# A change to a kernel

A Trainium2 kernel in Tile for eight cores. Each change is traced through the code before it is run; then its result is given, and at the end why.

## The inputs

From the reference program:

~~~python
D_MODEL = 1024
BATCH = 1
SEQ = 256
DEPTH = 2
CTX_LEN = 256
GRID_W = 64
NORM_EPS = 1e-6
N_BRANCHES = 3
GLA_HEADS = 4
GLA_DK = D_MODEL // (2 * GLA_HEADS)
GLA_DV = D_MODEL // GLA_HEADS
GLA_QK = GLA_HEADS * GLA_DK
GLA_V = GLA_HEADS * GLA_DV
GLA_RANK = 16
GLA_TEMP = 16.0
GLA_CHUNK = 64
HEAD_DIM = 128
ATT_Q_HEADS = D_MODEL // HEAD_DIM
ATT_KV_HEADS = ATT_Q_HEADS // 4
ATT_GROUP = ATT_Q_HEADS // ATT_KV_HEADS
ATT_Q = ATT_Q_HEADS * HEAD_DIM
ATT_KV = ATT_KV_HEADS * HEAD_DIM
ROPE_THETA = 10000.0
Q_BLOCK = 128
LRU_WIDTH = D_MODEL
LRU_BLOCKS = 8
LRU_BW = LRU_WIDTH // LRU_BLOCKS
LRU_C = 8.0
LRU_CONV = 4
LRU_CONV_LEFT = 2
D_FF = 2816
FFN_CONV = 3
FFN_CONV_LEFT = 1
IN_SPLITS = (GLA_QK, GLA_QK, GLA_V, GLA_V, GLA_RANK, GLA_RANK,
             ATT_Q, ATT_KV, ATT_KV, LRU_WIDTH, LRU_WIDTH, N_BRANCHES * D_MODEL)
D_IN = 2 * GLA_QK + 2 * GLA_V + 2 * GLA_RANK + ATT_Q + 2 * ATT_KV + 2 * LRU_WIDTH + N_BRANCHES * D_MODEL
~~~

## The kernel

This version passes the check below. Parts that the changes do not touch are left out, as marked.

~~~python
import math
import ml_dtypes
import numpy as np
import concourse.bass as bass
from concourse import mybir
BF = mybir.dt.bfloat16
F32 = mybir.dt.float32
U8 = mybir.dt.uint8
ALU = mybir.AluOpType
AF = mybir.ActivationFunctionType
ET = mybir.EngineType
AX = mybir.AxisListType
ALL = ("core_a", "core_b", "hbm")
G8 = [list(range(8))]
D = 1024
EPS = 1e-6
MTS = (128, 128, 96)
NF, NB = 13, 16
# ... lines 19 to 36 left out
    ident = np.eye(128, dtype=np.float32).astype(bf)
    d = np.arange(128)
    axis, half, j = d // 64, (d % 64) // 32, d % 32
# ... lines 40 to 43 left out
    rope = np.concatenate([np.cos(ang), np.sin(ang)], axis=1).astype(bf)
    rot = np.zeros((128, 128), np.float32)
# ... lines 46 to 55 left out
    hs = ((p[:, None] // 32 == p[None, :] // 32) & (p[:, None] % 16 == p[None, :] % 16)).astype(np.float32)
    return hs, ident, rope, rot.astype(bf), np.concatenate([mf, mb], axis=1)
def kernel(tc, ins, outs):
    nc = tc.nc
    V, S, P, PE, SP = nc.vector, nc.scalar, nc.gpsimd, nc.tensor, nc.sync
# ... lines 61 to 69 left out
    with es:
        cst = es.enter_context(tc.sbuf_pool(name="cst", bufs=1))
        wp = es.enter_context(tc.sbuf_pool(name="wp", bufs=1))
        ap_ = es.enter_context(tc.sbuf_pool(name="act", bufs=1))
        tmp = es.enter_context(tc.sbuf_pool(name="tmp", bufs=1))
        sm = es.enter_context(tc.sbuf_pool(name="sm", bufs=3))
        ps = es.enter_context(tc.psum_pool(name="ps", bufs=8))
        def ft(name):
            return tmp.tile([128, 512], F32, name=name, tag="F", bufs=NF)
        def bt(name):
            return tmp.tile([128, 512], BF, name=name, tag="B", bufs=NB)
        def bank(dt=F32, shape=None, name="pst"):
            return ps.tile(shape or [128, 512], dt, name=name, tag="bank")
        xin = bt("xin")
        prow = cst.tile([92, 128], BF, name="prow")
        ident = cst.tile([128, 128], BF, name="ident")
        pida = S.partition_id()
        for t_ in range(2):
            for h_ in range(2):
                for q_, n_, p_, src in ((SP, 0, pid, "x"), (S, 64, pida, "ctx")):
                    xo = q_.snap(128 * t_ + 16 * p_)
# ... lines 91 to 113 stand in the diff
            "aq": 3104 + 128 * pid, "ak": 4128 + 128 * (pid // 4), "ly": 5664 + 128 * pid, "r": 2048 + 128 * pid,
            "g0": 6688 + 128 * pid, "g1": 7712 + 128 * pid, "g2": 8736 + 128 * pid,
        }
        win, wbr, wout, wup, wdn = {}, {}, {}, {}, {}
        snapped = {}
        def load_seg(l, n_, hold=None):
            w_ = {"lr": 32, "vv": 384}.get(n_, 128)
            t = wp.tile([128, 8, w_], BF, name="w_" + n_)
            win[l, n_] = t
            hold_(t[0:1, 0, 0:1], hold)
            for j, m_ in enumerate(("v0", "v1", "av") if n_ == "vv" else (n_,)):
                if m_ not in snapped:
                    snapped[m_] = offs[m_] if isinstance(offs[m_], int) else SP.snap(offs[m_])
                cw = min(w_, 128)
                SP.dma_start(
                    out=t[:, :, 128 * j:128 * j + cw],
                    in_=ins["w_in"][l, :, bass.ds(snapped[m_], cw)].rearrange("(k p) c -> p k c", p=128),
                )
        def load_br(l, hold=None):
# ... lines 133 to 138 left out
            t = wp.tile([128, D], BF, name="wout")
# ... lines 140 to 142 left out
        def load_up(l, hold=None):
            t = wp.tile([128, 8, 2, 352], BF, name="wup")
            wup[l] = t
            hold_(t[0:1, 0, 0, 0:1], hold)
            for gv in range(2):
                SP.dma_start(
                    out=t[:, :, gv, :],
                    in_=ins["ffn_w_up"][l, :, bass.ds(up_off + 2816 * gv, 352)].rearrange("(k p) c -> p k c", p=128),
                )
        def load_dn(l):
            t = wp.tile([128, 3, D], BF, name="wdn")
# ... lines 154 to 162 stand in the diff
            (10, 18, ins["lru_b_gates"].rearrange("l d g p -> (l d g) p")),
            (18, 22, ins["lru_lambda"].rearrange("l d p -> (l d) p")),
            (22, 26, ins["gla_b_decay"].rearrange("l d p -> (l d) p")),
            (8, 10, ins["lru_conv_b"][:, :]),
            (26, 28, ins["gla_norm_g"][:, :]),
# ... lines 168 to 178 stand in the diff
        V.memset(zeros[:], 0.0)
        atf = cst.tile([128, 512], BF, name="atf")
        atb = cst.tile([128, 512], BF, name="atb")
        V.memset(atf[:], 0.0)
# ... lines 183 to 191 stand in the diff
        V.memset(epsc[:, 2:3], 1e-18)
        V.memset(epsc[:, 3:4], -math.log(4.0))
        X = cst.tile([128, 512], F32, name="X")
        def allgather(dst, src, pattern, n=16):
            with tc.collective(replica_groups=G8, shared_outs=[dst], sems=1) as c:
                (r,) = c.sems
                c.remote_dma_broadcast_einops(dst, src, remote_sem=r, repeat=pattern)
                c.wait_inc(r, n, acquire=[dst])
        def alltoall(dst, src, pattern, n=16):
            with tc.collective(replica_groups=G8, shared_outs=[dst], sems=1) as c:
                (r,) = c.sems
                c.remote_dma_broadcast_einops(dst, src, remote_sem=r, rearrange=pattern)
                c.wait_inc(r, n, acquire=[dst])
        tset = lambda n_: S.preload_act_table_set(n_)
        SET_A, SET_B, SET_S, SET_C = "natural_log_exp_and_others", "exp_and_others", "softplus", "silu_and_others"
        def act(out, in_, f, **kw):
            return S.activation(out, in_, f, **kw)
        def row_rstd(ss, n, scale):
            p_ = bank(name="p_hs")
            PE.matmul(p_[0:n, 0:1], hsum[0:n, 0:n], ss, start=True, stop=True)
            u = sm.tile([128, 1], F32, name="rs_u")
            act(u[0:n, :], p_[0:n, 0:1], AF.Ln, scale=scale, bias=epsc[0:n, 0:1])
# ... lines 214 to 222 stand in the diff
            r = row_rstd(ss[0:n, :], n, 1.0 / 1024.0)
            xh = bt("xh")
            V.tensor_scalar(xh[0:n, :], src, r, None, ALU.mult)
            pt = bank(BF, [128, 4, 128], name="psT")
# ... lines 227 to 245 stand in the diff
            for k in range(8):
# ... lines 247 to 261 stand in the diff
        V.tensor_copy(par[:], p_par[:])
        bada = lambda l: par[:, 16 + 6 * l:22 + 6 * l]
        gain = lambda l, g: par[:, 28 + 32 * l + 8 * g:36 + 32 * l + 8 * g]
        ec = sm.tile([128, 16], F32, name="ec")
# ... lines 266 to 273 left out
        def mod_part(l):
            p_ = bank(F32, [128, 6, 2], name="psmod")
            mine = sm.tile([128, 6, 2], F32, name="mm", bufs=1)
            for j in range(6):
                for k in range(8):
                    PE.matmul(p_[:, j, :], wada[l][:, k, 128 * j:128 * j + 128], silc[:, k, :], start=(k == 0), stop=(k == 7))
            V.tensor_tensor(mine[:], p_[:], bada(l).unsqueeze(2).broadcast_to([128, 6, 2]), ALU.add)
            m = cst.tile([128, 8, 12], F32, name="mods", bufs=2)
            return m, mine
        def mod_view(m):
            return m[:].rearrange("p r f -> p (r f)").rearrange("p (v k s) -> p v k s", v=6, k=8)
# ... lines 285 to 288 left out
        def row_vec(m, j, l, g, fac, name):
# ... lines 290 to 293 left out
                V.tensor_copy(be[:, :, j_], bv[:, :, j_ // 2].rearrange("p (h k) -> p k h", h=2).unsqueeze(3).broadcast_to([128, 4, 2, 16]))
            p_ = bank(name="p_bv")
            for k in range(4):
                PE.matmul(p_[:, 128 * k:128 * k + 128], be[:, k].rearrange("p j h a -> p (j h a)"), ident[:], start=True, stop=True)
# ... lines 298 to 316 stand in the diff
                    SP.dma_start(out=wg[:, l], in_=ins["lru_w_gates"][l, :, :, 0].rearrange("d g i j -> i (d g) j"))
        rot = cst.tile([128, 128], BF, name="rot")
        rope = cst.tile([128, 2, 256], BF, name="rope")
        mask = cst.tile([128, 2, 512], U8, name="mask")
        SP.dma_start(out=mask[:], in_=d_mask[:, :].rearrange("p (a b) -> p a b", a=2))
        SP.dma_start(out=rot[:], in_=d_rot[:, :])
        SP.dma_start(out=rope[:], in_=d_rope[:, :].rearrange("p (a b) -> p a b", a=2))
# ... lines 324 to 327 left out
        SP.dma_start(out=frow[0:6], in_=fsl(ins["ffn_conv_w"].rearrange("l t c -> (l t) c")))
        SP.dma_start(out=frow[6:8], in_=fsl(ins["ffn_conv_b"]))
# ... lines 330 to 336 left out
        qn_g = lambda l: lpar[:, 28 + l:29 + l]
# ... lines 338 to 343 left out
        gkn = cst.tile([128, 2], F32, name="gkn")
# ... lines 345 to 351 left out
        V.tensor_scalar(ncoef[:], lsp[:], 4.0, None, ALU.mult)
        cdiag = cst.tile([128, 2, 4, 128], BF, name="cdiag")
        def make_cdiag(l):
            for k in range(4):
# ... lines 356 to 362 stand in the diff
                for m in range(3):
                    w_ = MTS[m]
                    PE.transpose(p_f[0:w_, 3 * gv + m, :], frow[:, gv, 128 * m:128 * m + w_], ident[0:8, 0:8])
# ... lines 366 to 388 stand in the diff
            nt = 512 - t0
            hN = modulated(hin, A1, S1)
            if l == 1:
                load_br(1, hN[0:1, 7, 0:1])
                load_out(1)
                load_up(1)
# ... lines 395 to 412 stand in the diff
                PE.matmul(p_z[:], wdec[:, l, dd, :], lr, start=True, stop=True)
                sp_ = ft("sp%d" % dd)
                act(sp_[:], p_z[:], AF.Softplus, scale=-1.0, bias=nbd[:, l, dd:dd + 1])
                sps.append(sp_)
            tset(SET_B)
            c0t = ft("cumf")
            V.tensor_tensor_scan(c0t[:], sps[0][:], zeros[:], 0.0, ALU.add, ALU.add)
# ... lines 420 to 426 stand in the diff
                PE.matmul(p_xc[:].rearrange("p (s t) -> p s t", s=2), cdiag[:, l, k, :], xpad[:, :, k:k + 256], start=(k == 0), stop=(k == 3))
            xc = bt("xc")
            act(xc[:], p_xc[:], AF.Identity, bias=conv_b(l))
            p_k = proj("k")
            tg = {}
            for dd in range(2):
                for g in range(2):
                    p_g = bank(name="p_gate")
                    PE.matmul(p_g[:], wg[:, l, 2 * dd + g, :], xc[:], start=True, stop=True)
# ... lines 436 to 442 stand in the diff
            db = ft("db")
            mids_f = c0t[:].rearrange("p (n t) -> p n t", n=4)[:, :, 63:64]
            mids_b = c1t[:, 0:512].rearrange("p (n t) -> p n t", n=4)[:, :, 64:65]
            midsub(df, c0t[:], mids_f.broadcast_to([128, 4, 128]))
# ... lines 447 to 464 left out
            qd, ki = [], []
            for dd in range(2):
                k_ = bt("ki%d" % dd)
                V.tensor_tensor(k_[:], p_k[:], E[dd][1][:], ALU.mult)
                q_ = bt("qd%d" % dd)
# ... lines 470 to 476 stand in the diff
            yw = ft("yw")
            V.scalar_tensor_tensor(yw[:, t0:], ysq[:, t0:], 1.0, p_y[:, t0:], ALU.add, ALU.mult)
            p_r = proj("r", need=True)
            rt = ft("rt")
# ... lines 481 to 483 left out
            la, lt = [], []
            for dd in range(2):
# ... lines 486 to 489 left out
                la.append(a)
                lt.append(t)
            yt = ft("yt")
            act(yt[:, t0:], yw[:, t0:], AF.Tanh, scale=0.7978845608028654)
# ... lines 494 to 500 stand in the diff
                V.scalar_tensor_tensor(gx[:], tg[dd, 1][:], 1.0, xc[:], ALU.add, ALU.mult)
                m2s.append(m2)
                gxs.append(gx)
# ... lines 504 to 510 stand in the diff
                act(lm[:], m2s[dd][:], AF.Ln, bias=epsc[:, 2:3])
# ... lines 512 to 525 stand in the diff
                    sl = slice(128 * n, 128 * n + 128)
                    PE.matmul(p_a[:, sl], ki[dd][:, sl], qd[dd][:, sl], start=True, stop=True)
                V.copy_predicated(at[:, t0:], mask[:, dd, t0:], p_a[:, t0:])
            p_kt = bank(BF, [128, 6, 128], name="p_kt")
            order = [(0, 0), (0, 1), (0, 2), (1, 1), (1, 0), (1, 3)]
            for j, (dd, n) in enumerate(order):
# ... lines 532 to 562 stand in the diff
            for st in range(3):
                for dd in range(2):
                    j = 3 * dd + st
                    if dd == 0:
                        p_u = bank(name="p_u")
# ... lines 568 to 572 left out
            for st in range(3):
                for dd in range(2):
# ... lines 575 to 579 left out
                        V.tensor_scalar(tb[:], pus[j], e_, None, ALU.mult)
                    else:
                        w_ = bt("wst")[:, 0:256]
                        V.tensor_tensor(w_, pus[j], prev[dd][:], ALU.add)
# ... lines 584 to 617 stand in the diff
                for n in range(n0, 4):
                    sl = slice(128 * n, 128 * n + 128)
                    parts = [(vt[:, n, vs], atf[:, sl]), (vt[:, n, vs], atb[:, sl])]
                    for dd in range(2):
                        if (dd, n) in T:
# ... lines 623 to 630 stand in the diff
                act(sq[:, t0:], p_ov[hf_][:, t0:], AF.Square)
                PE.matmul(p_s[:, t0:], ones[:], sq[:, t0:], start=(hf_ == 0), stop=(hf_ == 1))
            ln = ft("aln")
# ... lines 634 to 727 stand in the diff
                act(junk[0:nr, :], py, AF.Square, accum_out=ss[0:nr, :])
                t = ft("yb")
# ... lines 730 to 792 stand in the diff
                tset(SET_S)
            else:
                ob = bt("ob")
# ... lines 796 to 799 left out
        for j in range(2):
            for h_ in range(2):
                q_ = 32 * j + 16 * h_
                SP.dma_start(out=ov[j, h_], in_=oall[q_:q_ + 16, :, :])
~~~

## The check

Each version is built for the chip and then run in the instruction-level simulator with its race detector on. The run must end, and the outputs must be finite and agree with the reference within bounds. A version can fail by a data race, a semaphore race, a deadlock, NaN or inf, wrong values, a read of memory that it has not written, or a refusal by the build. The simulator fills memory that was never written with NaN and refuses most reads of bytes that still belong to an earlier tile. Tile gives a tile its slot at its first write; tiles of one tag take their slots in the order in which the code first writes them, while other ready work may be reordered; a deadlock over slots is found when the kernel is built.

## Change 1, to the kernel above

~~~diff
--- before.py
+++ after.py
@@ -91,23 +91,31 @@
                     r_ = n_ + 32 * t_ + 16 * h_
                     q_.dma_start(out=xin[r_:r_ + 16, :], in_=ins[src][0, bass.ds(xo, 16), 512 * h_:512 * h_ + 512])
         P.dma_start(out=ident[:], in_=d_id[:, :])
+        wada = {}
+        wada[0] = wp.tile([128, 8, 768], BF, name="wada")
+        def ada_part(l, h_):
+            return wada[l][:, 4 * h_:4 * h_ + 4, :], ins["w_ada"][l, 512 * h_:512 * h_ + 512, :].rearrange("(k p) c -> p k c", p=128)
+        o_, i_ = ada_part(0, 0)
+        P.dma_start(out=o_, in_=i_)
         P.dma_start(out=prow[0:8, :], in_=ins["c"][0, :].rearrange("(k p) -> k p", p=128))
         P.dma_start(out=prow[8:16, :], in_=ins["c_ctx"][:].rearrange("(k p) -> k p", p=128))
         P.dma_start(out=prow[16:28, :], in_=ins["b_ada"].rearrange("l (i q) -> (l i) q", i=6))
         P.dma_start(out=prow[28:92, :], in_=ins["norm_gains"].rearrange("l g (k p) -> (l g k) p", p=128))
         hsum = cst.tile([128, 128], F32, name="hsum")
         P.dma_start(out=hsum[:], in_=d_hs[:, :])
+        o_, i_ = ada_part(0, 1)
+        P.dma_start(out=o_, in_=i_)
         es.enter_context(tc.manual_schedule(engines={ET.Activation, ET.PE, ET.SP}))
         def hold_(t, hold):
             if hold is not None:
                 V.tensor_copy(t, hold)
-        wada = {}
         def load_ada(l, hold=None):
             t = wp.tile([128, 8, 768], BF, name="wada")
             hold_(t[0:1, 0, 0:1], hold)
+            wada[l] = t
             for h_ in range(2):
-                SP.dma_start(out=t[:, 4 * h_:4 * h_ + 4, :], in_=ins["w_ada"][l, 512 * h_:512 * h_ + 512, :].rearrange("(k p) c -> p k c", p=128))
-            wada[l] = t
+                o_, i_ = ada_part(l, h_)
+                SP.dma_start(out=o_, in_=i_)
         offs = {
             "lr": 3072, "lx": 4640 + 128 * pid, "q": 128 * (pid // 2), "k": 512 + 128 * (pid // 2),
             "v0": 1024 + 128 * pid, "v1": 1024 + 128 * (pid + 1 - 2 * (pid % 2)), "av": 4384 + 128 * (pid // 4),
@@ -154,9 +162,7 @@
             wdn[l] = t
             SP.dma_start(out=t[:, 0:2, :], in_=ins["ffn_w_down"][l, 0:256, :].rearrange("(m p) c -> p m c", p=128))
             SP.dma_start(out=t[0:96, 2, :], in_=ins["ffn_w_down"][l, 256:352, :])
-        load_ada(0)
         load_seg(0, "lr")
-        load_seg(0, "lx")
         lrow = cst.tile([32, 128], BF, name="lrow")
         for r0, r1, src in (
             (0, 8, ins["lru_conv_w"].rearrange("l t p -> (l t) p")),
@@ -168,11 +174,11 @@
             (28, 30, ins["att_q_norm_g"][:, :]),
             (30, 32, ins["att_k_norm_g"][:, :]),
         ):
-            P.dma_start(out=lrow[r0:r1, :], in_=src)
+            SP.dma_start(out=lrow[r0:r1, :], in_=src)
         wdec = cst.tile([32, 2, 2, 128], BF, name="wdec")
         V.memset(wdec[:], 0.0)
         for dd in range(2):
-            S.dma_start(out=wdec[16 * dd:16 * dd + 16, :, dd, :], in_=ins["gla_w_decay"][:, dd].rearrange("l r c -> r l c"))
+            SP.dma_start(out=wdec[16 * dd:16 * dd + 16, :, dd, :], in_=ins["gla_w_decay"][:, dd].rearrange("l r c -> r l c"))
         ones = cst.tile([128, 128], BF, name="ones")
         V.memset(ones[:], 1.0)
         zeros = cst.tile([128, 512], BF, name="zeros")
@@ -183,9 +189,6 @@
         V.memset(atb[:], 0.0)
         xpad = cst.tile([128, 2, 260], BF, name="xpad")
         V.memset(xpad[:], 0.0)
-        upads = [cst.tile([128, 2, 258], BF, name="upad%d" % i) for i in range(4)]
-        for t in upads:
-            V.memset(t[:], 0.0)
         epsc = cst.tile([128, 4], F32, name="epsc")
         V.memset(epsc[:, 0:1], EPS)
         V.memset(epsc[:, 1:2], 128.0 * EPS)
@@ -214,9 +217,18 @@
             r = sm.tile([128, 1], F32, name="rs_r")
             act(r[0:n, :], u[0:n, :], AF.Exp, scale=-0.5)
             return r[0:n, :]
-        def gathered(al, nj):
-            return al[:].rearrange("p r (k j a) -> p r k j a", k=8, a=16), nj
-        def norm_send(src, n, gather=True):
+        def warm(n):
+            p_ = bank(name="p_warm")
+            for _ in range(n):
+                PE.matmul(p_[:], ones[:], zeros[:], start=True, stop=True)
+        def exchange(parts):
+            with tc.collective(replica_groups=G8, shared_outs=[d_ for d_, _ in parts], sems=len(parts)) as c:
+                rs_ = list(c.sems)
+                for r_, (d_, s_) in zip(rs_, parts):
+                    c.remote_dma_broadcast_einops(d_, s_, remote_sem=r_, repeat="R p f -> S p R f")
+                for r_, (d_, s_) in zip(rs_, parts):
+                    c.wait_inc(r_, 16, acquire=[d_])
+        def norm_send(src, n, extra=None, nwarm=8):
             sq = bt("sq")
             ss = sm.tile([128, 1], F32, name="ss")
             act(sq[0:n, :], src, AF.Square, accum_out=ss[0:n, :])
@@ -227,19 +239,15 @@
             for k in range(4):
                 PE.transpose(pt[:, k, 0:n], xh[0:n, 128 * k:128 * k + 128], ident[0:n, 0:n])
             nj = n // 32
-            mine = tmp.tile([128, 8 * 16 * nj], BF, name="hTmine%d" % nj, bufs=1)
-            for h_ in range(2):
-                o = mine[:, 64 * nj * h_:64 * nj * h_ + 64 * nj].rearrange("p (k j a) -> p k j a", k=4, a=16)
-                i_ = pt[:, :, 0:n].rearrange("p k (j h a) -> p h k j a", h=2, a=16)[:, h_]
-                if h_ == 0:
-                    act(o, i_, AF.Copy)
-                else:
-                    V.tensor_copy(o, i_)
-            al = ap_.tile([128, 8, 8 * 16 * nj], BF, name="hTall", tag="hTall")
-            if not gather:
-                return al, mine, nj
-            allgather(al[:], mine[:], "R p f -> S p R f")
-            return gathered(al, nj)
+            mine = tmp.tile([128, 4 * n], BF, name="hTmine%d" % nj, bufs=1)
+            V.tensor_copy(mine[:].rearrange("p (k t) -> p k t", k=4), pt[:, :, 0:n])
+            al = ap_.tile([128, 8, 4 * n], BF, name="hTall", tag="hTall")
+            parts = [(al[:], mine[:])]
+            if extra is not None:
+                parts.append(extra())
+            exchange(parts)
+            warm(nwarm)
+            return al[:].rearrange("p r (k j h a) -> p r k j h a", k=4, h=2, a=16), nj
         def modulated(al_nj, A, Sh):
             al, nj = al_nj
             hN = ap_.tile([128, 8, 128 * nj], BF, name="hN", tag="hN")
@@ -247,15 +255,13 @@
                 for s in range(nj // 2):
                     t_ = 128 * (nj - 2) if s == 0 else 0
                     o = hN[:, k, t_:t_ + 256].rearrange("p (j r a) -> p j r a", j=2, r=8)
-                    i_ = al[:, :, k, 2 * s:2 * s + 2, :].rearrange("p r j a -> p j r a")
+                    i_ = al[:, :, k % 4, 2 * s:2 * s + 2, k // 4, :].rearrange("p r j a -> p j r a")
                     if k in (2, 5):
                         act(o, i_, AF.Identity, scale=A[:, k, s:s + 1], bias=Sh[:, k, s:s + 1])
                     else:
                         V.tensor_scalar(o, i_, A[:, k, s:s + 1], Sh[:, k, s:s + 1], ALU.mult, ALU.add)
             return hN
         tset(SET_A)
-        al0, mine0, nj0 = norm_send(xin[:], 128, gather=False)
-        V.tensor_copy(X[:], xin[:])
         p_par = bank(BF, [128, 92], name="p_par")
         PE.transpose(p_par[:], prow[:], ident[0:92, 0:92])
         par = cst.tile([128, 92], F32, name="par")
@@ -298,19 +304,18 @@
             B = cst.tile([128, 512], BF, name=name)
             act(B[:], p_[:], AF.Copy)
             return B
-        m0t, m0mine = mod_part(0)
-        with tc.collective(replica_groups=G8, shared_outs=[al0[:], m0t[:]], sems=2) as c:
-            r0, r1 = c.sems
-            c.remote_dma_broadcast_einops(al0[:], mine0[:], remote_sem=r0, repeat="R p f -> S p R f")
-            c.remote_dma_broadcast_einops(m0t[:], m0mine[:].rearrange("p a b -> p (a b)"), remote_sem=r1, repeat="R p f -> S p R f")
-            c.wait_inc(r0, 16, acquire=[al0[:]])
-            c.wait_inc(r1, 16, acquire=[m0t[:]])
-        h0 = gathered(al0, nj0)
+        def mods0():
+            mt_["t"], mine = mod_part(0)
+            return mt_["t"][:], mine[:].rearrange("p a b -> p (a b)")
+        mt_ = {}
+        h0 = norm_send(xin[:], 128, mods0, 12)
+        V.tensor_copy(X[:], xin[:])
+        m0t = mt_["t"]
         m0 = mod_view(m0t)
         A1, S1 = scale_vec(m0, 1, 0, 0, "A1_0"), m0[:, 0]
         late = m0t[0:1, 7, 0:1]
-        for n_ in ("q", "k", "ly", "r", "vv", "aq", "ak", "g2", "g1", "g0"):
-            load_seg(0, n_, late if n_ == "q" else None)
+        for n_ in ("lx", "q", "k", "ly", "r", "aq", "ak", "vv", "g2", "g0", "g1"):
+            load_seg(0, n_, late if n_ == "lx" else None)
             if n_ == "q":
                 wg = cst.tile([128, 2, 4, 128], BF, name="wg")
                 for l in range(2):
@@ -356,7 +361,6 @@
                 V.tensor_scalar(cdiag[:, l, k, :], ident[:], lpar[:, 4 * l + k:4 * l + k + 1], None, ALU.mult)
         make_cdiag(0)
         fpar = cst.tile([128, 6, 8], F32, name="fpar")
-        fdiag = {}
         def make_fpar():
             p_f = bank(BF, [128, 6, 8], name="p_f")
             for gv in range(2):
@@ -366,23 +370,15 @@
             for gv in range(2):
                 V.tensor_copy(fpar[:, 3 * gv:3 * gv + 2, :], p_f[:, 3 * gv:3 * gv + 2, :])
                 V.tensor_copy(fpar[0:96, 3 * gv + 2, :], p_f[0:96, 3 * gv + 2, :])
-        def make_fdiag(l):
-            t = cst.tile([128, 18, 128], BF, name="fdiag")
-            for gv in range(2):
-                for tap in range(3):
-                    for m in range(3):
-                        w_ = MTS[m]
-                        V.tensor_scalar(t[0:w_, (gv * 3 + m) * 3 + tap, 0:w_], ident[0:w_, 0:w_],
-                                        fpar[0:w_, 3 * gv + m, 3 * l + tap:3 * l + tap + 1], None, ALU.mult)
-            fdiag[l] = t
         rows = {}
         def mods_rest(l, m):
             rows[l] = (row_vec(m, 2, l, 1, 0.5, "B1_%d" % l), scale_vec(m, 4, l, 2, "A2_%d" % l), m[:, 3], row_vec(m, 5, l, 3, 1.0, "B2_%d" % l))
         hin = h0
-        pend = ["lr", "lx", "q", "k", "ly", "r", "vv", "aq", "ak", "g2", "g1", "g0"]
-        def next_seg(l, hold):
-            if l == 0 and pend:
-                load_seg(1, pend.pop(0), hold)
+        pend = ["lr", "lx", "q", "k", "ly", "r", "aq", "ak", "vv", "g2", "g0", "g1"]
+        def next_segs(l, n, hold):
+            if l == 0:
+                for i in range(n):
+                    load_seg(1, pend.pop(0), hold if i == 0 else None)
         for l in range(2):
             last = l == 1
             t0 = 256 if last else 0
@@ -395,18 +391,18 @@
                 load_dn(1)
             def lhs_tok(k, i):
                 return hN[:, k, 128 * i:128 * i + 128]
-            def proj(name, need=False):
-                w_ = 32 if name == "lr" else 128
-                p_ = bank(name="pj_" + name)
+            def proj(*names, need=False):
                 f0 = t0 if need else 0
-                W = win[l, name]
+                ps_ = [bank(name="pj_" + n_) for n_ in names]
                 for k in range(8):
-                    PE.matmul(p_[0:w_, f0:], W[:, k, :], hN[:, k, f0:], start=(k == 0), stop=(k == 7))
-                return p_
-            p_lr = proj("lr")
+                    for n_, p_ in zip(names, ps_):
+                        w_ = 32 if n_ == "lr" else 128
+                        PE.matmul(p_[0:w_, f0:], win[l, n_][:, k, :], hN[:, k, f0:], start=(k == 0), stop=(k == 7))
+                return ps_ if len(names) > 1 else ps_[0]
+            p_lr, p_lx = proj("lr", "lx")
             lr = bt("lr")[0:32, :]
             V.tensor_copy(lr, p_lr[0:32, :])
-            p_lx = proj("lx")
+            act(xpad[:, :, 2:258], p_lx[:].rearrange("p (s t) -> p s t", s=2), AF.Copy)
             sps = []
             for dd in range(2):
                 p_z = bank(name="pz%d" % dd)
@@ -420,7 +416,6 @@
             c1t = tmp.tile([128, 513], F32, name="cumb", bufs=1)
             V.memset(c1t[:, 0:1], 0.0)
             V.tensor_tensor_scan(c1t[:, 1:513], sps[1][:], zeros[:], 0.0, ALU.add, ALU.add)
-            act(xpad[:, :, 2:258], p_lx[:].rearrange("p (s t) -> p s t", s=2), AF.Copy)
             p_q = proj("q", need=True)
             p_xc = bank(name="p_xc")
             for k in range(4):
@@ -436,7 +431,6 @@
                     t = (ft if g == 0 else bt)("tg%d%d" % (dd, g))
                     act(t[:], p_g[:], AF.Tanh, scale=0.5, bias=hbg[:, l, 2 * dd + g:2 * dd + g + 1])
                     tg[dd, g] = t
-            next_seg(l, tg[1, 1][0:1, 0:1])
             def midsub(dst, src, mids):
                 V.tensor_tensor(dst[:].rearrange("p (n t) -> p n t", n=4), src.rearrange("p (n t) -> p n t", n=4), mids, ALU.subtract)
             df = ft("df")
@@ -470,7 +464,6 @@
                 V.scalar_tensor_tensor(q_[:, t0:], p_q[:, t0:], 128.0 ** -0.5, E[dd][0][:, t0:], ALU.mult, ALU.mult)
                 qd.append(q_)
                 ki.append(k_)
-            next_seg(l, qd[1][0:1, 511:512])
             p_y = proj("ly", need=True)
             ysq = ft("ysq")
             act(ysq[:, t0:], p_y[:, t0:], AF.Square, scale=math.sqrt(0.044715))
@@ -494,7 +487,7 @@
             m2s, gxs = [], []
             for dd in range(2):
                 a2 = ft("a2")
-                act(a2[:], la[dd][:], AF.Square)
+                P.tensor_tensor(a2[:], la[dd][:], la[dd][:], ALU.mult)
                 m2 = ft("m2%d" % dd)
                 V.scalar_tensor_tensor(m2[:], a2[:], 1.0, lt[dd][:], ALU.add, ALU.mult)
                 gx = bt("gx%d" % dd)
@@ -504,7 +497,65 @@
             gy = bt("gy")
             V.scalar_tensor_tensor(gy[:, t0:], yt[:, t0:], 1.0, p_y[:, t0:], ALU.add, ALU.mult)
             tset(SET_A)
-            next_seg(l, gy[0:1, 511:512])
+            vt = tmp.tile([128, 4, 384], BF, name="vt", bufs=1)
+            def v_tile(i):
+                p_v = bank(name="p_v")
+                for k in range(8):
+                    PE.matmul(p_v[:, 0:384], lhs_tok(k, i), win[l, "vv"][:, k, :], start=(k == 0), stop=(k == 7))
+                if i < 2:
+                    V.tensor_copy(vt[:, i, :], p_v[:, 0:384])
+                else:
+                    act(vt[:, i, :], p_v[:, 0:384], AF.Copy)
+            allb = {}
+            def gather_branch(i, t):
+                d_ = ap_.tile([128, 8, nt], BF, name="ball%d" % i, tag=("shA", "shB", "shC")[i])
+                allgather(d_[:], t[:, t0:], "R p f -> S p R f")
+                allb[i] = d_
+            tgs = {}
+            pgs = {}
+            def gate_proj(i):
+                pgs[i] = proj("g%d" % i, need=True)
+            def gate_act(i):
+                t = bt("tgm%d" % i)
+                act(t[:, t0:], pgs[i][:, t0:], AF.Tanh, scale=0.5)
+                tgs[i] = t
+            qk = {}
+            def qk_sq(nm, p_, f0):
+                sq = bt("asq")
+                act(sq[:, f0:], p_[:, f0:], AF.Square)
+                p_s = bank(name="p_ss")
+                PE.matmul(p_s[:, f0:], ones[:], sq[:, f0:], start=True, stop=True)
+                return p_s
+            def qk_norm(nm, p_, p_s, gap, f0):
+                ln = ft("aln")
+                act(ln[:, f0:], p_s[:, f0:], AF.Ln, bias=epsc[:, 1:2])
+                rr = ft("arr")
+                act(rr[:, f0:], ln[:, f0:], AF.Exp, scale=-0.5)
+                xn = bt("xn" + nm)
+                V.scalar_tensor_tensor(xn[:, f0:], p_[:, f0:], gap, rr[:, f0:], ALU.mult, ALU.mult)
+                qk[nm] = xn
+            def qk_rope(nm):
+                xn = qk[nm]
+                p_rot = bank(name="p_rot")
+                PE.matmul(p_rot[:, 0:256], rot[:], xn[:, 256:512], start=True, stop=True)
+                t1 = bt("rp1")[:, 0:256]
+                V.tensor_tensor(t1, xn[:, 256:512], rope[:, 0, :], ALU.mult)
+                t2 = bt("rp2")[:, 0:256]
+                V.tensor_tensor(t2, p_rot[:, 0:256], rope[:, 1, :], ALU.mult)
+                V.tensor_tensor(xn[:, 256:512], t1, t2, ALU.add)
+            n0 = t0 // 128
+            p_aq = proj("aq", need=True)
+            p_ak = proj("ak")
+            v_tile(0)
+            ps_q = qk_sq("q", p_aq, t0)
+            ps_k = qk_sq("k", p_ak, 0)
+            qk_norm("q", p_aq, ps_q, qn_g(l), t0)
+            v_tile(1)
+            qk_norm("k", p_ak, ps_k, gkn[:, l:l + 1], 0)
+            v_tile(2)
+            qk_rope("q")
+            v_tile(3)
+            qk_rope("k")
             srs = []
             for dd in range(2):
                 lm = ft("lm")
@@ -512,14 +563,6 @@
                 sr = bt("sr%d" % dd)
                 act(sr[:], lm[:], AF.Exp, scale=0.5, bias=epsc[:, 3:4])
                 srs.append(sr)
-            vt = tmp.tile([128, 4, 384], BF, name="vt", bufs=1)
-            for i in range(4):
-                p_v = bank(name="p_v")
-                for k in range(8):
-                    PE.matmul(p_v[:, 0:384], lhs_tok(k, i), win[l, "vv"][:, k, :], start=(k == 0), stop=(k == 7))
-                act(vt[:, i, :], p_v[:, 0:384], AF.Copy)
-            p_aq = proj("aq", need=True)
-            n0 = t0 // 128
             for dd, at in ((0, atf), (1, atb)):
                 p_a = bank(name="p_att")
                 for n in range(n0, 4):
@@ -532,31 +575,18 @@
                 PE.transpose(p_kt[:, j, :], ki[dd][:, 128 * n:128 * n + 128], ident[:])
             kt_ = tmp.tile([128, 6, 128], BF, name="kt_", bufs=1)
             V.tensor_copy(kt_[:], p_kt[:])
-            p_ak = proj("ak")
-            hs = []
-            for dd in range(2):
-                u = bt("u")
-                V.tensor_tensor(u[:], srs[dd][:], gxs[dd][:], ALU.mult)
-                h = bt("hs%d" % dd)
-                if dd == 0:
-                    V.tensor_tensor_scan(h[:], la[dd][:], u[:], 0.0, ALU.mult, ALU.add)
-                else:
-                    hf = ft("hsf")[:, 0:256]
-                    V.tensor_tensor_scan(hf[:, ::-1], la[dd][:, 0:256][:, ::-1], u[:, 0:256][:, ::-1], 0.0, ALU.mult, ALU.add)
-                    if not last:
-                        V.tensor_copy(h[:, 0:256], hf)
-                    V.tensor_tensor_scan(h[:, 256:512][:, ::-1], la[dd][:, 256:512][:, ::-1], u[:, 256:512][:, ::-1], hf[:, 0:1], ALU.mult, ALU.add)
-                hs.append(h)
-            V.tensor_tensor(hs[0][:, t0:], hs[0][:, t0:], hs[1][:, t0:], ALU.add)
-            brL = ap_.tile([128, 512], BF, name="br2")
-            V.tensor_tensor(brL[:, t0:], hs[0][:, t0:], gy[:, t0:], ALU.mult)
-            allb = {}
-            def gather_branch(i, t):
-                d_ = ap_.tile([128, 8, nt], BF, name="ball%d" % i, tag=("shA", "shB", "shC")[i])
-                allgather(d_[:], t[:, t0:], "R p f -> S p R f")
-                allb[i] = d_
-            gather_branch(2, brL)
-            next_seg(l, brL[0:1, 511:512])
+            PT = ap_.tile([128, 4, 512], BF, name="PT", tag="shD")
+            scs = {}
+            for i in range(3, n0 - 1, -1):
+                nk = 256 if i < 2 else 512
+                p_s = bank(name="p_sc")
+                PE.matmul(p_s[:, 0:nk], qk["q"][:, 128 * i:128 * i + 128], qk["k"][:, 0:nk], start=True, stop=True)
+                nm_ = sm.tile([128, 1], F32, name="nmax", bufs=4)
+                V.tensor_reduce(nm_[:], p_s[:, 0:nk], op=ALU.max, axis=AX.X, negate=True)
+                pr = bt("prob")
+                sm_ = sm.tile([128, 1], F32, name="ssum", bufs=4)
+                act(pr[:, 0:nk], p_s[:, 0:nk], AF.Exp, bias=nm_[:], accum_out=sm_[:])
+                scs[i] = (nk, pr, sm_)
             T = {}
             prev = {}
             pus = {}
@@ -584,34 +614,17 @@
                         V.tensor_scalar(tb[:], w_, e_, None, ALU.mult)
                     prev[dd] = tb
                     T[dd, nxt] = tb
-            qk = {}
-            def qk_sq(nm, p_, f0):
-                sq = bt("asq")
-                act(sq[:, f0:], p_[:, f0:], AF.Square)
-                p_s = bank(name="p_ss")
-                PE.matmul(p_s[:, f0:], ones[:], sq[:, f0:], start=True, stop=True)
-                return p_s
-            def qk_norm(nm, p_, p_s, gap, f0):
-                ln = ft("aln")
-                act(ln[:, f0:], p_s[:, f0:], AF.Ln, bias=epsc[:, 1:2])
-                rr = ft("arr")
-                act(rr[:, f0:], ln[:, f0:], AF.Exp, scale=-0.5)
-                xn = bt("xn" + nm)
-                V.scalar_tensor_tensor(xn[:, f0:], p_[:, f0:], gap, rr[:, f0:], ALU.mult, ALU.mult)
-                qk[nm] = xn
-            def qk_rope(nm):
-                xn = qk[nm]
-                p_rot = bank(name="p_rot")
-                PE.matmul(p_rot[:, 0:256], rot[:], xn[:, 256:512], start=True, stop=True)
-                t1 = bt("rp1")[:, 0:256]
-                V.tensor_tensor(t1, xn[:, 256:512], rope[:, 0, :], ALU.mult)
-                t2 = bt("rp2")[:, 0:256]
-                V.tensor_tensor(t2, p_rot[:, 0:256], rope[:, 1, :], ALU.mult)
-                V.tensor_tensor(xn[:, 256:512], t1, t2, ALU.add)
-            ps_q = qk_sq("q", p_aq, t0)
-            ps_k = qk_sq("k", p_ak, 0)
-            qk_norm("q", p_aq, ps_q, qn_g(l), t0)
-            qk_norm("k", p_ak, ps_k, gkn[:, l:l + 1], 0)
+            gate_proj(1)
+            for i in range(3, n0 - 1, -1):
+                nk, pr, sm_ = scs[i]
+                ri = sm.tile([128, 1], F32, name="rinv")
+                V.reciprocal(ri[:], sm_[:])
+                pn = bt("probn")
+                V.tensor_scalar(pn[:, 0:nk], pr[:, 0:nk], ri[:], None, ALU.mult)
+                p_t = bank(BF, [128, 4, 128], name="p_pt")
+                for kt in range(nk // 128):
+                    PE.transpose(p_t[:, kt, :], pn[:, 128 * kt:128 * kt + 128], ident[:])
+                V.tensor_copy(PT[:, 0:nk // 128, 128 * i:128 * i + 128], p_t[:, 0:nk // 128, :])
             p_ov = [bank(name="p_ov0"), bank(name="p_ov1")]
             for hf_ in range(2):
                 vs = slice(128 * hf_, 128 * hf_ + 128)
@@ -623,8 +636,33 @@
                             parts.append((T[dd, n][:, vs], qd[dd][:, sl]))
                     for j, (a_, b_) in enumerate(parts):
                         PE.matmul(p_ov[hf_][:, sl], a_, b_, start=(j == 0), stop=(j == len(parts) - 1))
-            qk_rope("q")
-            qk_rope("k")
+            p_o = bank(name="p_ao")
+            for kt in range(4):
+                PE.matmul(p_o[:, 256:512], vt[:, kt, 256:384], PT[:, kt, 256:512], start=(kt == 0), stop=(kt == 3))
+            if not last:
+                for kt in range(2):
+                    PE.matmul(p_o[:, 0:256], vt[:, kt, 256:384], PT[:, kt, 0:256], start=(kt == 0), stop=(kt == 1))
+            brA = ap_.tile([128, 512], BF, name="br1")
+            act(brA[:, t0:], p_o[:, t0:], AF.Copy)
+            gather_branch(1, brA)
+            hs = []
+            for dd in range(2):
+                u = bt("u")
+                V.tensor_tensor(u[:], srs[dd][:], gxs[dd][:], ALU.mult)
+                h = bt("hs%d" % dd)
+                if dd == 0:
+                    V.tensor_tensor_scan(h[:], la[dd][:], u[:], 0.0, ALU.mult, ALU.add)
+                else:
+                    hf = ft("hsf")[:, 0:256]
+                    V.tensor_tensor_scan(hf[:, ::-1], la[dd][:, 0:256][:, ::-1], u[:, 0:256][:, ::-1], 0.0, ALU.mult, ALU.add)
+                    if not last:
+                        V.tensor_copy(h[:, 0:256], hf)
+                    V.tensor_tensor_scan(h[:, 256:512][:, ::-1], la[dd][:, 256:512][:, ::-1], u[:, 256:512][:, ::-1], hf[:, 0:1], ALU.mult, ALU.add)
+                hs.append(h)
+            V.tensor_tensor(hs[0][:, t0:], hs[0][:, t0:], hs[1][:, t0:], ALU.add)
+            brL = ap_.tile([128, 512], BF, name="br2")
+            V.tensor_tensor(brL[:, t0:], hs[0][:, t0:], gy[:, t0:], ALU.mult)
+            gather_branch(2, brL)
             p_s = bank(name="p_gss")
             for hf_ in range(2):
                 sq = bt("asq")
@@ -634,94 +672,70 @@
             act(ln[:, t0:], p_s[:, t0:], AF.Ln, scale=1.0 / 256.0, bias=epsc[:, 0:1])
             rr = ft("arr")
             act(rr[:, t0:], ln[:, t0:], AF.Exp, scale=-0.5)
-            tset(SET_B)
             on = bt("on")
             V.scalar_tensor_tensor(on[:, t0:], p_ov[0][:, t0:], g8[:, l, :], rr[:, t0:], ALU.mult, ALU.mult)
             brG = ap_.tile([128, 512], BF, name="br0")
             V.tensor_tensor(brG[:, t0:], on[:, t0:], rs[:, t0:], ALU.mult)
             gather_branch(0, brG)
-            PT = ap_.tile([128, 4, 512], BF, name="PT", tag="shD")
-            tgs = {}
-            def gate(i):
-                p_ = proj("g%d" % i, need=True)
-                t = bt("tgm%d" % i)
-                act(t[:, t0:], p_[:, t0:], AF.Tanh, scale=0.5)
-                tgs[i] = t
-            scs = {}
-            for i in range(3, n0 - 1, -1):
-                nk = 256 if i < 2 else 512
-                p_s = bank(name="p_sc")
-                PE.matmul(p_s[:, 0:nk], qk["q"][:, 128 * i:128 * i + 128], qk["k"][:, 0:nk], start=True, stop=True)
-                nm_ = sm.tile([128, 1], F32, name="nmax", bufs=4)
-                V.tensor_reduce(nm_[:], p_s[:, 0:nk], op=ALU.max, axis=AX.X, negate=True)
-                pr = bt("prob")
-                sm_ = sm.tile([128, 1], F32, name="ssum", bufs=4)
-                act(pr[:, 0:nk], p_s[:, 0:nk], AF.Exp, bias=nm_[:], accum_out=sm_[:])
-                scs[i] = (nk, pr, sm_)
-            gate(2)
-            gate(0)
-            for i in range(3, n0 - 1, -1):
-                nk, pr, sm_ = scs[i]
-                ri = sm.tile([128, 1], F32, name="rinv")
-                V.reciprocal(ri[:], sm_[:])
-                pn = bt("probn")
-                V.tensor_scalar(pn[:, 0:nk], pr[:, 0:nk], ri[:], None, ALU.mult)
-                p_t = bank(BF, [128, 4, 128], name="p_pt")
-                for kt in range(nk // 128):
-                    PE.transpose(p_t[:, kt, :], pn[:, 128 * kt:128 * kt + 128], ident[:])
-                V.tensor_copy(PT[:, 0:nk // 128, 128 * i:128 * i + 128], p_t[:, 0:nk // 128, :])
-            p_o = bank(name="p_ao")
-            for kt in range(4):
-                PE.matmul(p_o[:, 256:512], vt[:, kt, 256:384], PT[:, kt, 256:512], start=(kt == 0), stop=(kt == 3))
-            if not last:
-                for kt in range(2):
-                    PE.matmul(p_o[:, 0:256], vt[:, kt, 256:384], PT[:, kt, 0:256], start=(kt == 0), stop=(kt == 1))
-            brA = ap_.tile([128, 512], BF, name="br1")
-            act(brA[:, t0:], p_o[:, t0:], AF.Copy)
-            gather_branch(1, brA)
-            gate(1)
-            if l == 0:
-                mods_rest(0, m0)
-                make_fpar()
-                make_fdiag(0)
-            tset(SET_A)
-            if l == 1:
-                make_fdiag(1)
+            tset(SET_B)
+            gate_proj(2)
+            gate_act(1)
+            gate_act(2)
+            gate_proj(0)
+            gate_act(0)
             acc = None
             ntile = nt // 128
             nr = 32 * ntile
             mixd = bt("mixd")
-            for i in (2, 0, 1):
+            for n_, i in enumerate((1, 2, 0)):
                 p_b = bank(name="p_b%d" % i)
                 for c_ in range(8):
                     PE.matmul(p_b[:, t0:], wbr[l][:, i, c_, :], allb[i][:, c_, :], start=(c_ == 0), stop=(c_ == 7))
                 t = ft("mx%d" % i)
                 V.scalar_tensor_tensor(t[:, t0:], tgs[i][:, t0:], 1.0, p_b[:, t0:], ALU.add, ALU.mult)
-                if acc is None:
+                if n_ == 0:
                     acc = t
-                elif i == 0:
-                    V.tensor_tensor(acc[:, t0:], acc[:, t0:], t[:, t0:], ALU.add)
                 else:
-                    V.tensor_tensor(mixd[:, t0:], acc[:, t0:], t[:, t0:], ALU.add)
-            def reduce_scatter(parts):
+                    o_ = acc if n_ == 1 else mixd
+                    V.tensor_tensor(o_[:, t0:], acc[:, t0:], t[:, t0:], ALU.add)
+            tset(SET_A)
+            if l == 0:
+                load_ada(1, allb[0][0:1, 7, 0:1])
+            def reduce_scatter(parts, npre, window):
                 ysd = ap_.tile([128, 2 * ntile, 512], BF, name="ysd", tag="shA")
                 yrc = ap_.tile([128, 8, 512], BF, name="yrc", tag="shB")
-                for j in range(ntile):
-                    i_ = (j + 2) % 4
-                    for h_ in range(2):
-                        p_ = bank(name="p_rs")
-                        pr_ = parts(i_, h_)
-                        for q_, (a_, b_) in enumerate(pr_):
-                            PE.matmul(p_[:], a_, b_, start=(q_ == 0), stop=(q_ == len(pr_) - 1))
-                        if h_ == 0:
-                            act(ysd[:, 2 * j, :], p_[:], AF.Copy)
-                        else:
-                            V.tensor_copy(ysd[:, 2 * j + 1, :], p_[:])
-                alltoall(yrc[0:nr, :, :], ysd[:], "R (S a) q c -> S (q a) R c")
+                todo = []
+                for q_ in range(2 * ntile):
+                    i_ = (q_ // 2 + 2) % 4
+                    todo.append([None, parts(i_, q_ % 2)])
+                def mms(q_, a_, b_):
+                    if todo[q_][0] is None:
+                        todo[q_][0] = bank(name="p_rs")
+                    pr_ = todo[q_][1]
+                    for n_ in range(a_, min(b_, len(pr_))):
+                        PE.matmul(todo[q_][0][:], pr_[n_][0], pr_[n_][1], start=(n_ == 0), stop=(n_ == len(pr_) - 1))
+                for q_ in range(npre):
+                    mms(q_, 0, 2)
+                for q_ in range(2 * ntile):
+                    mms(q_, 2 if q_ < npre else 0, 3)
+                    if q_ % 2 == 0:
+                        act(ysd[:, q_, :], todo[q_][0][:], AF.Copy)
+                    else:
+                        V.tensor_copy(ysd[:, q_, :], todo[q_][0][:])
+                hr = nr // 2
+                cuts = [(yrc[hr * u_:hr * u_ + hr, :, :], ysd[:, ntile * u_:ntile * u_ + ntile, :]) for u_ in range(2)]
+                with tc.collective(replica_groups=G8, shared_outs=[d_ for d_, _ in cuts], sems=2) as c:
+                    rs_ = list(c.sems)
+                    for r_, (d_, s_) in zip(rs_, cuts):
+                        c.remote_dma_broadcast_einops(d_, s_, remote_sem=r_, rearrange="R (S a) q c -> S (q a) R c")
+                    for r_, (d_, s_) in zip(rs_, cuts):
+                        c.wait_inc(r_, 16, acquire=[d_])
+                window()
+                warm(6)
                 py = bank(name="p_y")
                 for r_ in range(8):
                     PE.matmul(py[0:nr, :], ident[0:nr, 0:nr], yrc[0:nr, r_, :], start=(r_ == 0), stop=(r_ == 7))
-                return py[0:nr, :]
+                return py[0:nr, :], yrc[0:1, 0, 0:1]
             def post(py, B, scale, dst):
                 ss = sm.tile([128, 1], F32, name="ss2")
                 junk = bt("junk")
@@ -730,63 +744,54 @@
                 V.tensor_tensor(t[0:nr, :], py, B[0:nr, :], ALU.mult)
                 r = row_rstd(ss[0:nr, :], nr, scale)
                 V.scalar_tensor_tensor(dst, t[0:nr, :], r, X[0:nr, :], ALU.mult, ALU.add)
+            def mix_window():
+                if l == 0:
+                    mods_rest(0, m0)
+                    make_fpar()
+            py, got = reduce_scatter(lambda i_, h_: [(mixd[:, 128 * i_:128 * i_ + 128], wout[l][:, 512 * h_:512 * h_ + 512])], 0, mix_window)
+            next_segs(l, 4, got)
             B1, A2, S2, B2 = rows[l]
-            py = reduce_scatter(lambda i_, h_: [(mixd[:, 128 * i_:128 * i_ + 128], wout[l][:, 512 * h_:512 * h_ + 512])])
             post(py, B1, 1.0 / 4096.0, X[0:nr, :])
-            h2 = norm_send(X[0:nr, :], nr)
+            def mods1():
+                mt_["t"], mine = mod_part(1)
+                return mt_["t"][:], mine[:].rearrange("p a b -> p (a b)")
+            h2 = norm_send(X[0:nr, :], nr, mods1 if l == 0 else None)
             tset(SET_C)
             hF = modulated(h2, A2, S2)
-            if l == 0:
-                load_ada(1, hF[0:1, 0, 0:1])
-                while pend:
-                    next_seg(0, None)
+            next_segs(l, 5, hF[0:1, 0, 0:1])
             sg = nt // 256
             actT = tmp.tile([128, 3, 512], BF, name="actT")
-            ups = {}
-            def up_tile(m):
+            seg = lambda ap: ap.rearrange("p (s t) -> p s t", s=sg)
+            for m in range(3):
                 mw = MTS[m]
+                pu = [bank(name="p_up0"), bank(name="p_up1")]
+                for k in range(8):
+                    for gv in range(2):
+                        PE.matmul(pu[gv][0:mw, 0:nt], wup[l][:, k, gv, 128 * m:128 * m + mw], hF[:, k, :], start=(k == 0), stop=(k == 7))
+                cv = []
                 for gv in range(2):
-                    p_u = bank(name="p_up")
-                    for k in range(8):
-                        PE.matmul(p_u[0:mw, 0:nt], wup[l][:, k, gv, 128 * m:128 * m + mw], hF[:, k, :], start=(k == 0), stop=(k == 7))
-                    up_ = upads[(2 * m + gv) % 4]
-                    slot = up_[0:mw, 0:sg, 1:257]
-                    src = p_u[0:mw, 0:nt].rearrange("p (s t) -> p s t", s=sg)
-                    if gv == 0:
-                        act(slot, src, AF.Copy)
-                    else:
-                        V.tensor_copy(slot, src)
-                    ups[m, gv] = up_
-            def conv_tile(m):
-                mw = MTS[m]
-                uc = []
-                for gv in range(2):
-                    up_ = ups[m, gv]
-                    p_c = bank(name="p_cv")
-                    for tap in range(3):
-                        PE.matmul(p_c[0:mw, 0:nt].rearrange("p (s t) -> p s t", s=sg),
-                                  fdiag[l][0:mw, (gv * 3 + m) * 3 + tap, 0:mw],
-                                  up_[0:mw, 0:sg, tap:tap + 256], start=(tap == 0), stop=(tap == 2))
-                    uc.append(p_c)
+                    fp = lambda j: fpar[0:mw, 3 * gv + m, j:j + 1]
+                    c_ = ft("cv%d" % gv)
+                    act(c_[0:mw, 0:nt], pu[gv][0:mw, 0:nt], AF.Identity, scale=fp(3 * l + 1), bias=fp(6 + l))
+                    cs, us = seg(c_[0:mw, 0:nt]), seg(pu[gv][0:mw, 0:nt])
+                    V.scalar_tensor_tensor(cs[:, :, 1:256], us[:, :, 0:255], fp(3 * l), cs[:, :, 1:256], ALU.mult, ALU.add)
+                    V.scalar_tensor_tensor(cs[:, :, 0:255], us[:, :, 1:256], fp(3 * l + 2), cs[:, :, 0:255], ALU.mult, ALU.add)
+                    cv.append(c_)
                 sg_t = bt("silg")
-                act(sg_t[0:mw, 0:nt], uc[0][0:mw, 0:nt], AF.Silu, bias=fpar[0:mw, m, 6 + l:7 + l])
-                V.scalar_tensor_tensor(actT[0:mw, m, t0:512], uc[1][0:mw, 0:nt], fpar[0:mw, 3 + m, 6 + l:7 + l], sg_t[0:mw, 0:nt], ALU.add, ALU.mult)
-            up_tile(0)
-            up_tile(1)
-            conv_tile(0)
-            up_tile(2)
-            conv_tile(1)
-            conv_tile(2)
+                act(sg_t[0:mw, 0:nt], cv[0][0:mw, 0:nt], AF.Silu)
+                V.tensor_tensor(actT[0:mw, m, t0:512], cv[1][0:mw, 0:nt], sg_t[0:mw, 0:nt], ALU.mult)
             tset(SET_A)
+            def ffn_window():
+                if l == 0:
+                    mods_rest(1, mod_view(mt_["t"]))
+                    make_cdiag(1)
             if l == 0:
-                m1t, m1mine = mod_part(1)
-                allgather(m1t[:], m1mine[:].rearrange("p a b -> p (a b)"), "R p f -> S p R f")
-                m1 = mod_view(m1t)
+                m1 = mod_view(mt_["t"])
                 A1, S1 = scale_vec(m1, 1, 1, 0, "A1_1"), m1[:, 0]
-                mods_rest(1, m1)
-                make_cdiag(1)
-            py = reduce_scatter(lambda i_, h_: [
-                (actT[0:MTS[m], m, 128 * i_:128 * i_ + 128], wdn[l][0:MTS[m], m, 512 * h_:512 * h_ + 512]) for m in range(3)])
+            py, got = reduce_scatter(lambda i_, h_: [
+                (actT[0:MTS[m], m, 128 * i_:128 * i_ + 128], wdn[l][0:MTS[m], m, 512 * h_:512 * h_ + 512]) for m in range(3)],
+                5 if l == 0 else 4, ffn_window)
+            next_segs(l, 3, got)
             if l == 0:
                 post(py, B2, 1.0 / 1024.0, X[:])
                 hin = norm_send(X[:], 128)
~~~

### Trace

1. Hunks, in order.
   - `wada[0]` is made early and filled by two `P.dma_start`; `load_ada` keeps the tag "wada".
   - `lrow` and `wdec` loads move to SP; `upads` goes.
   - `norm_send` gets the layout `(k t)`, `exchange` (one or two semaphores) and `warm` (tag "bank"); `modulated` is re-indexed.
   - The first send and mods exchange move into `norm_send`; `lx` loads later.
   - `fdiag` goes; `next_segs` takes a count.
   - `proj` takes several names; the `xpad` copy moves up; `a2` moves to P.
   - Attention moves before the LRU scans; gathers run 1, 2, 0.
   - Gate products split from their tanh.
   - `reduce_scatter` gets pre-issued matmuls, two cuts and a window.
   - The FFN convolution moves to ACT and V, on tag "F".

2. Start-up. Who fills `wada[0]` before `mod_part(0)`? Parts `ada_part(0, 0)` and `(0, 1)` cover k 0..3 and 4..7, all eight. `par` is written by `V.tensor_copy(par[:], p_par[:])`, ahead of `norm_send(xin[:], 128, mods0, 12)`. `mt_ = {}` precedes that call. `X` is copied from `xin` right after, before any `post`.

3. HWDGE cannot cast, as the Trainium skill's DMA page says, so moving `lrow` from P to SP needs BF sources. The dtype lines are not printed. `xin`, `frow` and the old `wdec` load already fill BF tiles from inputs through SP or ACT. That supports BF inputs but does not show `lru_lambda` itself; a small doubt remains. The `wdec` DMA writes after `V.memset(wdec[:], 0.0)` to the same tile, a dependency Tile tracks.

4. Layout. Row index is 32j+16h+a, and `mine` holds (k, t) with t in 0..n-1. Is the free size kept? Old 128·nj with nj = n/32 equals 4n. The view `"p r (k j h a)"` with k=4, h=2, a=16 gives j = n/32. Feature block k reads `[k % 4, 2s:2s+2, k // 4]`: k=0 gives block 0, h 0; k=5 gives block 1, h 1, features 512+128; k=7 gives block 3, h 1. The load puts columns `512 * h_` in rows of that h, so all agree. With n=64, nj=2 and only s=0 runs, writing 0..255.

5. `exchange` gives each destination its own semaphore and waits 16 on each, so one transfer's increments cannot fill another's wait. `mods` has `bufs=2` and two tiles are made, so `m1` never displaces `m0`. `warm` writes a bank with `ones` and `zeros`, both memset earlier, and nobody reads the bank. Repeated start=True matmuls are on one engine and in order; the bank frees after the last.

6. Weight loads for layer 1. Counts 4 + 5 + 3 = 12 equal the length of `pend`, so no pop from an empty list and every `win[1, n]` exists. The first four (lr, lx, q, k) had their last layer-0 reader long before. `got` is `yrc[0:1, 0, 0:1]`, read by V into the tile ahead of the DMA. `load_ada(1, allb[0][0:1, 7, 0:1])` writes the single "wada" slot after `mod_part(0)`; SP issues it before the segment loads, and `mods1` on PE needs only that. No SP wait points to a later PE instruction that needs the same SP wait.

7. Banks, eight in all, with PE and ACT in written order. Could a PE write wait for a release that needs later PE work?
   - Through `p_r` the holders are `p_q`, `p_k`, `p_y`; `qd`, `ki` and `gy` release them from earlier results.
   - Then aq, ak, v0, ssq, ssk, v1, v2, rot, v3, rot. ACT order is square q, square k, ln/exp q, ln/exp k, copy v2, copy v3. Copy v3 needs PE v3, which follows rot q, and rot q needs `xn` q from earlier ACT work. No cycle.
   - Four `p_sc`, three `p_u` and g1 are eight at most; `p_sc` is released by the reduce and Exp, which need nothing later.
   - g1 stays held through p_pt, p_ov0, p_ov1, p_ao, p_gss. Only g1, both ov and one of ao and gss need coexist: four. `brA` is copied before the squares on ACT, and `p_o` precedes `p_gss` on PE.
   - `gate_act(1)` then frees g1 before g0's tanh.

8. Tag "B", 16 slots. `gx`, `sr`, `gy` now live through attention. At the fourth prob: qd 2, rs 1 (its allocation is unprinted, counted here), gx 2, gy 1, sr 2, xn 2, prob 4 = 14; both `ki` are released by transposes ahead of `p_sc`. `tb` is added at width 256 through `prev[dd][:]`, so it is not a 512-wide `bt`. Then wst adds at most two, and xn goes once the scores finish; each probn is released by its transposes. Earlier, ki 2, qd 2, rs, gx 2, gy, asq 2, xn 2, rp 2, sr 2 is 16, and asq and rp go without any later ACT work. Closed. Tag "F" holds la and m2 pairs plus short aln, arr, lm; no growth near 13 follows from the printed lines.

9. `P.tensor_tensor(a2[:], la..., la..., ALU.mult)`: does it touch PSUM, which GpSimd cannot? The lists `la` hold the `a` tiles, whose allocation is left out; they feed scans in SBUF use alongside `lt`, and eight banks could hardly hold them through attention. Tile orders `m2` after it.

10. Attention. With `last`, i runs 3, 2; PT columns 256..511 are written for kt 0..3, exactly what `p_o` reads. In layer 0, i = 1, 0 have nk=256, so kt 0..1, again what is read. Ln, Exp, Square and Copy run under `SET_A`, which the skill's ScalarE page lists with both exp and ln; the gate Tanh comes after `tset(SET_B)`.

11. `reduce_scatter`. FFN, layer 0: eight outputs, `npre` 5. Five banks hold m=0,1; the third term is added by `mms(q_, 2, 3)`, with start only at n_=0. With the two m=2 up banks that is seven, and the m=2 activation needs no further PE work. Outputs 5..7 run 0..3 whole. Layer 1: four outputs, all pre-issued. In the mix, parts have length 1 and `min(3, 1)` issues once. Five open groups sit in five banks, so no `first_mm` clears another.

12. Cuts. Layer 0: hr=64, q 0..3 to partitions 0..63 and 4..7 to 64..127, each 16q+a as before. Layer 1: hr=32, q 0..1 and 2..3. Separate semaphores, both awaited with acquire. `ysd` takes shA after `allb[0]`'s readers, including the hold copy, which is traced earlier. `rows[0]` is filled in `mix_window` before its lookup, `rows[1]` in `ffn_window`.

13. FFN convolution. ACT writes w1·u+b over all nt; V adds w0·u[t-1] to 1..255 and w2·u[t+1] to 0..254 in each 256 segment, matching the zero-padded taps. In place on identical patterns, one PSUM input each. `fpar` rows 96..127 of m=2 are unwritten, but `fp` stops at mw=96. `fp(3 * l + tap)` and `fp(6 + l)` match the frow rows.

14. Nothing followed to a failure. The riskiest new accesses are the two half-`yrc` transfers, closed by a semaphore and `c.wait_inc(r_, 16, acquire=[d_])` for each half. Residual doubt rests on unprinted input dtypes and tile allocations. The forecast is that the version passes.

Verdict before the run: it passes the check (chance of passing: 77 in 100).

### Result

The version passed the check.

## Why change 1 passed

A near version read memory that it had not written, or went out of bounds:

~~~text
concourse.bass_interp.WorkerFailure: Worker process crashed during simulation: 2 (exit code 1), 3 (exit code 1), 4 (exit code 1), 5 (exit code 1), 6 (exit code 1), 7 (exit code 1), 8 (exit code 1)
Worker 2 raised RuntimeError: Attempt to read data for sbuf tensor cdiag_345 (id: 63) accessed memory that's uninitialized
(The other workers' errors are in this exception's `raised`, and on stderr.)
~~~

From that version to this one:

~~~diff
--- before.py
+++ after.py
@@ -785,4 +785,5 @@
                 if l == 0:
                     mods_rest(1, mod_view(mt_["t"]))
+                    make_cdiag(1)
             if l == 0:
                 m1 = mod_view(mt_["t"])
~~~

The place that could most easily break is a per-layer table whose maker moves. `cdiag` is one tile `[128, 2, 4, 128]`. Layer l's convolution reads `cdiag[:, l, k, :]` into `p_xc`, and the printed writer of slice l is `make_cdiag(l)`, a `V.tensor_scalar` over `ident` and `lpar`. `make_cdiag(0)` runs before the layer loop. The change deletes the old `make_cdiag(1)` after `mods_rest(1, m1)`, and puts it into `ffn_window`.

That function is passed as `window` and called inside `reduce_scatter`; its body runs in layer 0 only, under `if l == 0:`, so V's writes are traced before layer 1's matmuls and Tile orders the read after them.

The near version differs by that one line only. There slice 1 has no writer, and worker 2 stopped with `sbuf tensor cdiag_345` "uninitialized". The message names the tensor, not the instruction; the reader is very likely layer 1's `p_xc` matmul. The rule, from the check's text and the message, is that the simulator refuses such a read of memory the kernel never wrote.

The two `yrc` halves hold because each has its own semaphore and `acquire=[d_]`, which makes this core's later reads wait for the count.

On a chip. No chip run of this version is shown, and a pass in the simulator leaves that open.

The trace in hindsight. The forecast was right, but no step checked who writes `cdiag` slice 1: step 12 covers `rows[1]` in `ffn_window` and passes over `make_cdiag(1)`, the line the near version lacks. Step 13 checked `fpar`, step 6 `win[1, n]`.

Step 8's second count holds: its list, ki 2, qd 2, rs 1, gx 2, gy 1, asq 2, xn 2, rp 2, sr 2, adds to 16, and it rightly omits the two bf16 `tg` tiles, which `gx` has consumed by then. 

The pass settles, for the build and the simulator, the input dtypes doubted in step 3 and the slot and bank cycles of steps 7 and 8. Steps 3, 8 and 9 rested on left-out lines.

To carry over. When an edit moves a call that fills one layer's slice of a shared tile into a callback, check that the callback still makes the call, for that layer, before the slice's first read.
